# A change to a kernel

A Trainium2 kernel in raw Bass. Each change is traced through the code before it is run; then its result is given, and at the end why.

## The inputs

From the reference program:

~~~python
D_MODEL = 2048
BATCH = 1
SEQ = 256
DEPTH = 1
CTX_LEN = 256
GRID_W = 64
N_DIR = 2
D_MIX = D_MODEL
SSD_WIDTH = D_MIX // 2
GDN_WIDTH = D_MIX - SSD_WIDTH
SSD_HEAD_DIM = 64
SSD_HEADS = SSD_WIDTH // SSD_HEAD_DIM
SSD_GROUPS = 2
SSD_HEADS_PER_GROUP = SSD_HEADS // SSD_GROUPS
SSD_STATE = 128
SSD_CONV_DIM = SSD_WIDTH + 2 * SSD_GROUPS * SSD_STATE
GDN_HEAD_DIM = 128
GDN_HEADS = GDN_WIDTH // GDN_HEAD_DIM
GDN_CONV_DIM = 3 * GDN_WIDTH
CONV_K = 5
CHUNK = 128
EPS = 1e-6
OFF_XBC = D_MIX
OFF_DT = OFF_XBC + SSD_CONV_DIM
OFF_QKV = OFF_DT + N_DIR * SSD_HEADS
OFF_BETA = OFF_QKV + GDN_CONV_DIM
OFF_ALPHA = OFF_BETA + N_DIR * GDN_HEADS
IN_DIM = OFF_ALPHA + N_DIR * GDN_HEADS
DEPTH_2 = 2
ATTN_WIDTH = D_MODEL // 2
CONV_WIDTH = D_MODEL - ATTN_WIDTH
N_HEADS = 8
HEAD_DV = ATTN_WIDTH // N_HEADS
HEAD_DK = HEAD_DV // 2
N_CONV_GROUPS = 8
CONV_K_2 = 3
D_FF = 4 * D_MODEL
NUM_BUCKETS = 32
MAX_DISTANCE = 128
MAX_EXACT = NUM_BUCKETS // 2
Q_BLOCK = 128
NEG = -1e30
def setup_inputs(seed=0):
    out = dict(first_inputs(seed))
    for name, value in second_inputs(seed + 1).items():
        if name != "x":
            out[name + "_2"] = value
    return out
def setup_inputs(seed=0):
    import zlib
    import numpy as np
    out = dict(_drawn_inputs(seed))
    spreads = {}
    factors = {'conv_ssd_b': 4.064,
     'ssd_d': 2.739,
     'gdn_norm_w': 3.864,
     'q_norm_g_2': 7.083,
     'k_norm_g_2': 5.802,
     'lambda_q1_2': 2.673,
     'subln_g_2': 4.763}
    for name, (base, spread) in spreads.items():
        noise = np.random.default_rng([zlib.crc32(name.encode()), seed]).standard_normal(out[name].shape)
        drawn = base * np.exp(spread * noise) if base else spread * noise
        out[name] = jnp.asarray(drawn.astype(out[name].dtype))
    for name, factor in factors.items():
        out[name] = (out[name] * factor).astype(out[name].dtype)
    return out
~~~

## The kernel

This version passes the check below. Parts that the changes do not touch are left out, as marked.

~~~python
import math
import numpy as np
import concourse.bass as bass
from concourse import mybir
from contextlib import ExitStack
F32 = mybir.dt.float32
F32R = mybir.dt.float32r
ACT = mybir.ActivationFunctionType
ALU = mybir.AluOpType
AX = mybir.AxisListType
ds = bass.ds
P = 128
D = 2048
KT = D // P
L = 256
T = 512
C = T // P
ROW = 64
HG = 8
# ... lines 20 to 24 left out
LEVELS = 7
PACKED = 5
B32 = 32
# ... lines 28 to 35 left out
U_SMALL = 48 - N_GATE
U_GDN = U_SMALL + 1
U_BC = U_GDN + 4 * HG
# ... lines 39 to 45 left out
RAW = 4
# ... lines 47 to 52 left out
NATIVE = tuple(n for n in range(U_SMALL) if n % 4 == 2)
SPLIT = [n for n in range(U_SMALL + SPL) if n not in NATIVE]
# ... lines 55 to 57 left out
N_CONST = KEEP + (6 + 2 * LEVELS) * P
# ... lines 59 to 63 left out
                  ("conv2", LAYERS * HEADS * 3), ("qg", LAYERS), ("kg", LAYERS), ("subln", LAYERS),
                  ("lam", LAYERS * 4 * DK)):
    PAR[_name] = (_at, _w)
    _at += _w
# ... lines 68 to 75 stand in the diff
MLP_ORDER = (("up", 0), ("up", 1), ("down", 0), ("up", 2), ("down", 1), ("up", 3), ("down", 2), ("down", 3))
ORDER = (("up", 0), ("up", 1), ("down", 0), ("up", 2), ("down", 1), ("up", 3), ("down", 2), ("down", 3))
KINDS_G = ("raw", "cum", "beta", "kb", "end", "dec")
KINDS_S = ("raw", "cum", "dt", "dte", "dec")
ORDER = ((2, 3, 0, 1), (3, 2, 1, 0))
def constants():
    i, j = np.arange(P)[:, None], np.arange(P)[None, :]
    out = np.zeros((P, N_CONST), np.float32)
    def put(name, k, a):
        at = CONST[name] + k * P
        out[:, at:at + P] = a
# ... lines 87 to 92 left out
    for d in range(2):
        le = i <= j if d == 0 else i >= j
        lt = j < i if d == 0 else j > i
        put("tri", d, le)
        put("pos", d, np.where(lt, 0.0, BIG))
# ... lines 98 to 113 stand in the diff
    n = np.maximum(dist, 0)
    exact = BUCKETS // 2
    nf = np.maximum(n, exact).astype(np.float32)
    ratio = np.log(nf / np.float32(exact)) / np.float32(math.log(128 / exact))
    large = exact + (ratio * np.float32(BUCKETS - exact)).astype(np.int32)
    bucket = np.where(n < exact, n, np.minimum(large, BUCKETS - 1))
    bucket = np.where(dist < 0, BUCKETS, bucket)
    return (np.arange(BUCKETS + 1)[:, None] == bucket[None, :]).astype(np.float32)
def ada_group(g):
    return g // 2 + (4 if g % 2 == 0 else 0)
def stream_row(n):
    if not isinstance(n, int):
        return n + N_GATE
    if U_BC <= n < U_SSD:
        return U_BC + BC_ORDER[n - U_BC] + N_GATE
# ... lines 129 to 131 left out
class Unit:
    def __init__(self, c, i=0, groups=1):
        self.c, self.i, self.groups = c, i, groups
        self.n = c + i * (4 * groups)
        self.raw = c % RAW
        self.turn = c // RAW + i * groups
        self.bank = c % 2
# ... lines 139 to 141 left out
        self.split = self.n - (c - order) + 1
# ... lines 143 to 146 left out
    def ahead(self, k):
        return Unit(self.c + k, self.i, self.groups)
class Chain:
    def __init__(self, eng, sem):
        self.eng, self.sem, self.base, self.n = eng, sem, 0, 0
    def begin(self, i, per, start=0):
        self.before, self.per = self.base + self.n, per
        self.base, self.n = i * per + (self.before - start * per), 0
    def end(self, turns):
        assert self.n == self.per, f"{self.n} counted instructions in a turn, not {self.per}"
        self.base, self.n = self.before + turns * self.per, 0
    def add(self, instruction):
        instruction.then_inc(self.sem, 1)
        self.n += 1
        return self.base + self.n
    def wait(self, at=None):
        self.eng.wait_ge(self.sem, self.base + self.n if at is None else at)
    def link(self, instruction):
        self.add(instruction)
        self.wait()
def build(nc, stream, x_dram, const_dram, bucket_dram, par_dram, rel_dram, out_dram, scratch):
    ctx = ExitStack()
    with ctx:
# ... lines 170 to 173 left out
        def put(name, cols, dt=F32, at=None):
            if at is None:
                at = top["at"]
                top["at"] = at + 4 * cols
            assert at + 4 * cols <= 4 * 53200, (name, at + 4 * cols - 4 * 53200)
            assert at % 32 == 0, (name, at)
            return nc.alloc_sbuf_tensor_at(name, [P, cols], dt, offset=ARENA0 + at)
# ... lines 181 to 225 left out
        g_L = put("g_L", 8 * P)
        g_M = [put(f"g_M{j}", 8 * P) for j in range(2)]
        g_X = put("g_X", 8 * P)
        g_X32, g_U32, g_T32 = (g_X[:, k * 8 * B32:(k + 1) * 8 * B32] for k in range(3))
        g_U = put("g_U", 8 * P)
        g_T = put("g_T", 8 * P)
# ... lines 232 to 255 left out
        turned = put("turned", KT * L, at=shared)
# ... lines 257 to 280 left out
        psum = [ctx.enter_context(nc.psum_tensor(f"bank{k}", [P, 512], F32)) for k in range(8)]
        def K(name, k=0, w=P):
            at = CONST[name] + k * P
            return keep[:, at:at + w] if at < KEEP else masks[:, at - KEEP:at - KEEP + w]
# ... lines 285 to 287 left out
        IDENT, ONES = K("ident"), K("ones")
        EPS_C, QS_C, ONE_C, ZERO_C = (cols[:, k:k + 1] for k in range(4))
        raw_ready = [sem(f"raw_ready{r}") for r in range(RAW)]
        ld_x = [sem(f"ld_x{r}") for r in range(4)]
        gate_in = [sem(f"gate_in{r}") for r in range(2)]
        hi_ready, lo_ready, unit_done = sem("hi_ready"), sem("lo_ready"), sem("unit_done")
        names = """ld_par ld_masks ld_rel cols_set c_silu c_ready sq0 sq0_used x_sq x_sq_used ss1 rs1_ready coef_set shift_set
# ... lines 295 to 301 stand in the diff
            rel_mm rel_copy rel_out x_loaded ss_mm rs_ready h_hi_ready h_ready2 lam_e lam_d qk_f32 qk_sq rs_qk
            qk_ready qk_ss score_mm v_ready vt_mm vt_ready sc_ready p_exp p_ready pt_mm pt_ready
            av_mm av_sq av_ss av_rs attn_f32 attn_hi conv_f32 conv_hi yt_ready sx_upd relu_ready sq_relu hi_relu
            mlp_ready x_final out_done rel_set bias_ready dve_own act_own pool_own""".split()
        S = {n: sem(n) for n in names}
        def split_act(act, u):
            act.wait_ge(raw_ready[u.raw], (u.turn + 1) * 16)
            if u.frees is not None:
                act.wait_ge(unit_done, u.frees)
            act.copy(w_hi[u.slot][:], raw[u.raw][:]).then_inc(hi_ready, 1)
        def split_dve(dve, u):
            dve.wait_ge(hi_ready, u.split)
            dve.tensor_tensor(w_lo[u.slot][:], raw[u.raw][:], w_hi[u.slot][:], ALU.subtract).then_inc(lo_ready, 1)
        def unit_mm(pe, u, hi, lo, n, comes=None, order=None, part=(0, KT)):
            if part[0] == 0:
                pe.wait_ge(lo_ready, u.split)
# ... lines 318 to 336 left out
        def d3(ap, n):
            return ap.rearrange("p (a b) -> p a b", b=n)
        def rows4(ap):
            return ap.rearrange("p (r w) -> p r w", w=ROW + 2)[:, :, 0:ROW]
        def half_blocks(ap, level, d, which):
            w = 1 << level
            k = (d == 0) == (which == "new")
            return ap.rearrange("p (m two w) -> p m two w", two=2, w=w)[:, :, int(k)]
        def bc(ap2, n):
            return ap2.unsqueeze(2).broadcast_to([P, ap2.shape[1], n])
        def over(ap2, n):
            return ap2.unsqueeze(1).broadcast_to([P, n, ap2.shape[1]])
        block = ctx.enter_context(nc.Block())
        def tiles(eng, g, per, body, own=None):
# ... lines 351 to 361 left out
        def pairs(eng, head, per=0, own=None):
# ... lines 363 to 369 left out
            if own:
                own.end(HEADS // 2 - 1)
        @block.sync
        def _(sp):
            def load(n, r):
                at = stream_row(n)
                sp.dma_start(raw[r][:], stream[ds(at, 1) if not isinstance(at, int) else slice(at, at + 1)]
                             .rearrange("a p m -> p (a m)")).then_inc(raw_ready[r], 16)
            def free(n):
                if n in NATIVE:
                    sp.wait_ge(unit_done, n + 1)
                else:
                    sp.wait_ge(lo_ready, Unit(n).split)
            for n in range(RAW):
                load(n, n)
            for r in range(4):
                sp.dma_start(d3(xr[:, r * 4 * T:(r + 1) * 4 * T], T),
                             x_dram[r * 512:(r + 1) * 512, :].rearrange("(k p) t -> p k t", p=P)).then_inc(ld_x[r], 16)
            for n in range(RAW, U_SMALL + RAW):
                free(n - RAW)
                load(n, n % RAW)
            for begin, end in ((U_SMALL // RAW + 1, U_BC // RAW), ((U_LAYER + 12) // RAW, N_SEQ // RAW)):
                with sp.Fori(begin, end) as i:
                    for r in range(RAW):
                        sp.wait_ge(lo_ready, i * RAW + (r - RAW + 1 - len(NATIVE)))
                        load(i * RAW + r, r)
                if end == U_BC // RAW:
                    for n in range(end * RAW, (U_LAYER + 12) // RAW * RAW):
                        sp.wait_ge(lo_ready, n - RAW + 1 - len(NATIVE))
                        load(n, n % RAW)
                        if n == U_WOUT + 9:
                            sp.wait_ge(S["y_ready"], 4)
                            sp.dma_start(d3(x_res[:], L), x_dram[:, 0:L].rearrange("(k p) t -> p k t", p=P)).then_inc(S["x_loaded"], 16)
                        if n == U_LAYER + 7:
                            sp.wait_ge(S["flip_read"], 8)
                            sp.dma_start(scratch[1], bias[:]).then_inc(S["rel_out"], 16)
            for n in range(N_SEQ // RAW * RAW, N_SEQ):
                sp.wait_ge(lo_ready, n - RAW + 1 - len(NATIVE))
                load(n, n % RAW)
            for q in range(4):
                sp.wait_ge(S["x_final"], 4 * (q + 1))
                sp.dma_start(out_dram[q * 512:(q + 1) * 512, :].rearrange("(k p) t -> p k t", p=P),
                             d3(x_res[:, q * 4 * L:(q + 1) * 4 * L], L)).then_inc(S["out_done"], 16)
            sp.wait_ge(S["out_done"], 64)
            sp.wait_ge(S["rel_out"], 32)
        @block.gpsimd
        def _(pool):
# ... lines 417 to 431 left out
            with pool.Fori(0, HG) as i:
                pool.wait_ge(S["tok_used"], i + 1)
# ... lines 434 to 482 left out
        def _(pe):
            mm = pe.matmul
            def each(bank, pairs, w=P, at=0):
                for n, (lhs, rhs) in enumerate(pairs):
                    last = mm(psum[bank][:, at + n * w:at + (n + 1) * w], lhs, rhs, start=True, stop=True)
                return last
# ... lines 489 to 492 left out
            def blocks(buf, d, n=4):
                return [buf[:, (d * n + c) * P:(d * n + c + 1) * P] for c in range(n)]
# ... lines 495 to 497 left out
            mm(psum[5][0:16, 0:DIST], relb[0:BUCKETS + 1, :], onehot[0:BUCKETS + 1, :], start=True, stop=True).then_inc(S["rel_mm"], 1)
            def squares():
                pe.wait_ge(S["sq0_used"], KT)
                mm(psum[4][:], ONES, rs1[:], start=True, stop=True).then_inc(S["ss1"], 1)
# ... lines 502 to 517 left out
            def halves(u, out, q):
                for w, ready in ((w_hi, hi_ready), (w_lo, lo_ready)):
                    pe.wait_ge(ready, u.split)
# ... lines 521 to 539 left out
            turn(2, [sm_e[:, c * P:(c + 1) * P] for c in range(C)]).then_inc(S["sm_turned"], 1)
# ... lines 541 to 546 left out
            mm(d3(psum[4][:, 0:192], 48), ONES, log, start=True, stop=True).then_inc(S["sm_sums"], 1)
            first_unit(2)
            first_unit(3)
            def head(i):
                def ahead(j, k0, k1):
                    unit_mm(pe, Unit(U_GDN + 4 + j, i), u_hi3, u_lo3, T if j in (1, 2) else L, part=(k0, k1))
                pe.wait_ge(S["gw_ready"], i + 1)
                for d in range(2):
                    m = each(6 + d, [(g_w[:, d * 4 + c:d * 4 + c + 1].broadcast_to([P, P]), K("tri", d)) for c in range(C)])
                m.then_inc(S["g_rows"], 1)
                pe.wait_ge(S["sq_ready"], i + 1)
                mm(psum[2][:], ONES, g_X[:, 0:T], start=True, stop=True)
                mm(psum[3][:, 0:L], ONES, g_X[:, T:T + L], start=True, stop=True).then_inc(S["g_ss"], 1)
                ahead(0, 0, KT)
                pe.wait_ge(S["kn_ready"], i + 1)
                kn = [g_k[:, c * P:(c + 1) * P] for c in range(C)]
                each(2, [(k, k) for k in kn]).then_inc(S["gram"], 1)
                each(3, [(kn[c], g_q[:, c * P:(c + 1) * P]) for c in range(2)]).then_inc(S["gram"], 1)
                ahead(1, 0, 8)
                pe.wait_ge(S["u32_set"], i + 1)
                ahead(1, 8, 9)
                def tiles32(bank, w, lhs, rhs):
                    for b in range(8):
                        for g in range(P // B32):
# ... lines 571 to 614 stand in the diff
                        b = d * 4 + c
                        if step:
                            pe.wait_ge(S["s_ready"], i * 6 + (2 * (step - 1) + d + 2))
                            mm(psum[2 + d][:, P:2 * P], kn[c], g_S[:, d * P:(d + 1) * P], start=True, stop=True
                               ).then_inc(S["ks_mm"], 1)
                        if step >= 2:
                            a = d * 2 + c
# ... lines 622 to 628 stand in the diff
                        if step:
                            pe.wait_ge(S["r_ready"], i * 6 + (2 * (step - 1) + d + 2))
                            r = g_r[:, d * P:(d + 1) * P]
                        else:
# ... lines 633 to 639 stand in the diff
                        pe.wait_ge(S["vn_ready"], i * 8 + (2 * step + d + 1))
                        v = g_vn[:, d * P:(d + 1) * P]
                        if step < 3:
                            mm(psum[2 + d][:, 0:P], g_ke[:, b * P:(b + 1) * P], v, start=True, stop=True).then_inc(S["s_mm"], 1)
                        if step >= 2:
                            a = d * 2 + c
                            m = mm(psum[4][:, c * P:(c + 1) * P], v, g_A[:, a * P:(a + 1) * P],
                                   start=False, stop=(step == 3), skip_group_check=True)
                m.then_inc(S["o_mm"], 1)
                pe.wait_ge(S["osq_ready"], i + 1)
                mm(psum[5][:, 0:L], ONES, g_X[:, 0:L], start=True, stop=True).then_inc(S["oss"], 1)
# ... lines 651 to 657 left out
            for g in range(2):
                m = turn(2 + g, [s_bt[:, g * T + c * P:g * T + (c + 1) * P] for c in range(C)])
            for g in range(2):
                m = each(4, [(s_bt[:, g * T + c * P:g * T + (c + 1) * P], s_ct[:, g * L + c * P:g * L + (c + 1) * P])
# ... lines 662 to 669 left out
            for t in range(TS):
# ... lines 671 to 679 left out
                turn(2, [s_x[t % 2][:, c * P:(c + 1) * P] for c in range(C)]).then_inc(S["s_tok"], 1)
# ... lines 681 to 719 left out
            def flip(k):
                if k >= 5:
                    pe.wait_ge(S["flip_read"], k - 4)
                mm(psum[2 + k % 5][:], K("flip"), turned[:, k * 512:(k + 1) * 512], start=True, stop=True).then_inc(S["flip_mm"], 1)
# ... lines 724 to 758 left out
            for l in range(LAYERS):
# ... lines 760 to 771 left out
                def squares_sum(i, j):
                    pe.wait_ge(S["av_sq"], at(i, j))
                    mm(psum[7][:, L:2 * L], ONES, b_os[:], start=True, stop=True).then_inc(S["av_ss"], 1)
                def head(i, j):
# ... lines 776 to 788 left out
                    mm(psum[2][:], K("blk"), b_qs[:], start=True, stop=True).then_inc(S["qk_ss"], 1)
# ... lines 790 to 829 left out
        def _(act):
            own = Chain(act, S["act_own"])
            f = act.activation
            def root(out, in_, tmp, scale, last, bias=None):
                own.link(f(tmp, in_, ACT.Ln, bias=EPS_C, scale=scale))
# ... lines 835 to 841 stand in the diff
                m = act.copy(rows4(g_pad[j][:, 2:PADW]), d3(bank[:, 0:L], ROW))
# ... lines 843 to 849 stand in the diff
                m = f(d3(out[:, 0:L], ROW), rows4(g_acc[j][:, 0:264]), ACT.Silu)
                if j:
                    m = f(out[:, L:T], g_acc[j][:, 264:520], ACT.Silu)
                return m
            def squared():
                f(g_X[:, 0:T], g_k[:], ACT.Square)
                f(g_X[:, T:T + L], g_q[:], ACT.Square).then_inc(S["sq_ready"], 1)
            def head(i, more):
                u = Unit(U_GDN, i)
# ... lines 859 to 861 left out
                act.copy(gate, psum[z.bank][:, 0:L])
# ... lines 863 to 865 left out
                own.link(f(g_M[0][:, 0:T], psum[2][:], ACT.Ln, bias=EPS_C))
                f(g_M[0][:, T:T + L], g_M[0][:, T:T + L], ACT.Exp, bias=QS_C, scale=-0.5)
                f(g_M[0][:, 0:T], g_M[0][:, 0:T], ACT.Exp, scale=-0.5).then_inc(S["gr_ready"], 1)
                split_act(act, z.ahead(2))
                act.wait_ge(S["dpre"], i + 1)
                f(g_L[:], g_L[:], ACT.Exp, scale=-1.0)
                f(g_A[:], g_A[:], ACT.Exp)
                f(g_qd[:, 0:L], psum[6][:, 0:L], ACT.Exp)
# ... lines 874 to 895 stand in the diff
                        for b in range(8):
                            k = kind * 8 + b
                            m = act.mul(out[:, b * P:(b + 1) * P], psum[bank][:, b % 4 * P:(b % 4 + 1) * P], g_w[:, k:k + 1])
                        if level == 4:
                            m.then_inc(S["tok_used"], 1)
                act.wait_ge(S["aq_ready"], i + 1)
                for step in range(4):
                    for d in range(2):
                        act.wait_ge(S["vn_mm"], i * 8 + (2 * step + d + 1))
                        act.copy(g_vn[:, d * P:(d + 1) * P], psum[6 + d][:, 0:P]).then_inc(S["vn_ready"], 1)
                    if more and step in (0, 1):
                        silu(i, 1, 2 * step)
                    if step == 2:
                        f(gate, gate, ACT.Silu)
                act.wait_ge(S["o_mm"], i + 1)
                f(g_X[:, 0:L], psum[4][:, 0:L], ACT.Square).then_inc(S["osq_ready"], 1)
# ... lines 912 to 924 left out
            act.copy(d3(c4[:], 4)[:, :, 0:2], d3(cs[:], 2)).then_inc(S["c_silu"], 1)
# ... lines 926 to 937 left out
            def modulation_row(g):
                act.wait_ge(unit_done, 4 * g + 4)
                act.copy(mrow[g % 2][0:4, :], psum[6 + g % 2][0:4, :]).then_inc(S["mrow_ready"], 1)
# ... lines 941 to 972 left out
            act.copy(tm[:], psum[2][:]).then_inc(S["tm_ready"], 1)
# ... lines 974 to 992 left out
            def x_padded(u):
# ... lines 994 to 996 left out
                act.copy(s_pad[:, PADW:PADW + L], bank[:, L:T]).then_inc(S["sx_pad"], 1)
# ... lines 998 to 1022 left out
            act.copy(s_cb[:], psum[4][:]).then_inc(S["bc_tok"], 1)
# ... lines 1024 to 1030 left out
            def y_high(q):
                act.copy(a_hi[:, q * 1024:(q + 1) * 1024], x_res[:, q * 1024:(q + 1) * 1024]).then_inc(S["y_hi"], 1)
            for g in range(2):
                def tile(i, t, more):
                    act.wait_ge(S["s_pre"], i * 2 + (t + 1))
                    f(s_M[:], s_M[:], ACT.Exp)
                    f(s_C[:, 0:T], psum[3][:], ACT.Exp)
                    f(s_C[:, T:2 * T], psum[4][:], ACT.Exp).then_inc(S["s_exp"], 1)
                    if t == 4:
                        group_squares(0)
                    if t == 5:
                        group_root(0)
                    if more:
                        x_padded(Unit(U_SSD + 2 * t + 1, i))
                        x_silu(i, t + 1)
                        z_silu(i, t, Unit(U_SSD + 2 * t + 2, i))
                    else:
                        z_silu(i, t, Unit(U_SSD + 2 * t + 1, i))
# ... lines 1049 to 1080 left out
            def flipped(k):
                act.wait_ge(S["flip_mm"], k + 1)
                act.copy(bias[:, k * 512:(k + 1) * 512], psum[2 + k % 5][:]).then_inc(S["flip_read"], 1)
# ... lines 1084 to 1098 left out
            for l in range(LAYERS):
# ... lines 1100 to 1113 left out
                def pt_copy(i, j):
                    act.wait_ge(S["pt_mm"], at(i, j))
                    act.copy(b_pt[:], psum[6][:, 0:3 * P]).then_inc(S["pt_ready"], 1)
                def conv_high(i, j):
                    act.wait_ge(S["conv_f32"], at(i, j))
                    act.copy(a_hi[:, ds(i * (2 * L) + (HEADS + j) * L, L)], b_co[:]).then_inc(S["conv_hi"], 1)
# ... lines 1120 to 1125 left out
                def av_hi(i, j):
                    act.wait_ge(S["attn_f32"], at(i, j))
                    act.copy(a_hi[:, ds(i * (2 * L) + j * L, L)], b_o[:]).then_inc(S["attn_hi"], 1)
                def head(i, j):
# ... lines 1130 to 1148 left out
                    act.copy(b_vt[:], psum[5][:, 0:L]).then_inc(S["vt_ready"], 1)
# ... lines 1150 to 1165 left out
                for kind, q in MLP_ORDER:
                    def turn_(i, j):
                        u = Unit(c + j, i)
                        if kind == "up":
# ... lines 1170 to 1173 left out
                            act.copy(a_hi[:, ds(tile, L)], hbuf[:, (2 + j % 2) * L:(3 + j % 2) * L]).then_inc(S["hi_relu"], 1)
# ... lines 1175 to 1181 left out
        def _(dve):
            own = Chain(dve, S["dve_own"])
            tt, ts, stt = dve.tensor_tensor, dve.tensor_scalar, dve.scalar_tensor_tensor
# ... lines 1185 to 1200 left out
            tt(d3(c4[:], 4)[:, :, 2:4], d3(cs[:], 2), d3(c4[:], 4)[:, :, 0:2], ALU.subtract).then_inc(S["c_ready"], 1)
            dve.wait_ge(S["rel_mm"], 1)
            dve.tensor_copy(by_dist[0:16, :], psum[5][0:16, 0:DIST]).then_inc(S["rel_copy"], 1)
            def square_sum():
                for k in range(KT):
                    dve.wait_ge(S["sq0"], k + 1)
                    sq = xsq[:, (k % 2) * T:(k % 2 + 1) * T]
                    if k:
                        dve.wait_ge(S["sq0_used"], k)
                        tt(rs1[:], rs1[:], sq, ALU.add).then_inc(S["sq0_used"], 1)
                    else:
                        dve.tensor_copy(rs1[:], sq).then_inc(S["sq0_used"], 1)
            def coefs(p):
                dve.wait_ge(S["ada_cols"], 2 * p + 1)
                x = slice(32 + 8 * p, 40 + 8 * p)
                tt(d3(mods[:, x], 2), d3(psum[3][:, x], 2), bc(par("b_ada", 16 + 4 * p, 4), 2), ALU.add).then_inc(S["coef_set"], 1)
# ... lines 1217 to 1219 left out
            def shifts(p):
                dve.wait_ge(S["ada_cols"], 2 * p + 2)
                x = slice(8 * p, 8 * p + 8)
                tt(d3(mods[:, x], 2), d3(psum[5][:, x], 2), bc(par("b_ada", 4 * p, 4), 2), ALU.add).then_inc(S["shift_set"], 1)
# ... lines 1224 to 1272 left out
            tt(gend[:], gtot[:], gcum[:], ALU.subtract).then_inc(S["sm_cum"], 1)
# ... lines 1274 to 1297 left out
            dve.memset(g_r[:, P:2 * P], 0.0).then_inc(S["tok_used"], 1)
# ... lines 1299 to 1305 left out
            def head(i, more):
# ... lines 1307 to 1316 left out
                m.then_inc(S["dpre"], 1)
                dve.wait_ge(S["gr_ready"], i + 1)
                tt(g_q[:], g_q[:], g_M[0][:, T:T + L], ALU.mult)
                tt(g_k[:], g_k[:], g_M[0][:, 0:T], ALU.mult).then_inc(S["kn_ready"], 1)
                split_dve(dve, u.ahead(5))
                dve.wait_ge(S["dexp"], i + 1)
# ... lines 1323 to 1328 left out
                def half3(a, d):
                    return d3(a[:, d * 512:d * 512 + 512], P)
                def with_one(d):
                    return own.add(tt(half3(g_L, d), half3(g_L, d), over(IDENT, 4), ALU.add))
                def packed_mask(level):
                    at = CONST["level"] - KEEP
                    m = masks[:, at:at + 2 * LEVELS * P].rearrange("p (d r) -> p d r", d=2)[:, :, level * B32:(level + 1) * B32]
                    return m.unsqueeze(2).broadcast_to([P, 2, 4, B32])
                def packed(a):
                    return a.rearrange("p (d c j) -> p d c j", d=2, j=B32)
                def first_t32():
                    full = g_L[:].rearrange("p (d c j) -> p d c j", d=2, j=P)
                    for g in range(P // B32):
                        r = slice(g * B32, (g + 1) * B32)
                        m = tt(packed(g_T32)[r], full[r, :, :, r], packed_mask(0)[r], ALU.mult)
                    return own.add(m)
                def blocks32_to_full(out, src, d):
                    o = out[:, d * 512:d * 512 + 512].rearrange("p (c g j) -> p c g j", g=4, j=B32)
                    x = d3(src[:, d * P:(d + 1) * P], B32).unsqueeze(2).broadcast_to([P, 4, 4, B32])
                    k = d3(K("level", 2), B32).unsqueeze(1).broadcast_to([P, 4, 4, B32])
                    return tt(o, x, k, ALU.mult)
                l0 = decays(0)
                l1 = decays(1)
                own.wait(l0)
                with_one(0)
                own.wait(l1)
                own.wait(with_one(1))
# ... lines 1356 to 1371 stand in the diff
                            tt(g_A[:, d * L:(d + 1) * L], g_A[:, d * L:(d + 1) * L], psum[3][:, 0:L], ALU.mult)
                        for d in range(2):
                            m = tt(g_qd[:, d * L:(d + 1) * L], g_qd[:, d * L:(d + 1) * L], g_q[:], ALU.mult)
                        m.then_inc(S["aq_ready"], 1)
                    if level in SPLIT_AT:
                        split_dve(dve, u.ahead(SPLIT_AT[level]))
                    if level in CONV_AT:
                        (conv_head if more else conv_bc)(i, 1, CONV_AT[level])
# ... lines 1380 to 1395 stand in the diff
                        if step == 0:
                            m = dve.tensor_copy(s, add)
                        else:
                            m = stt(s, s, col(5, d, ORDER[d][step]), add, ALU.mult, ALU.add)
                        m.then_inc(S["s_ready"], 1)
                    for d in range(2):
                        c = ORDER[d][step + 1]
                        b = (d * 4 + c) * P
                        dve.wait_ge(S["ks_mm"], i * 6 + (2 * step + d + 1))
# ... lines 1405 to 1408 left out
                own.link(stt(g_vn[:], psum[4][:, 0:L], par("gdn_norm"), g_M[0][:, L:2 * L], ALU.mult, ALU.mult))
                z = x_res[:, ds(i * L + HG * L, L)]
                tt(z, z, g_vn[:], ALU.mult).then_inc(S["head_done"], 1)
# ... lines 1412 to 1414 left out
            split_dve(dve, Unit(U_GDN + 4))
# ... lines 1416 to 1431 left out
            def y_low(q, n):
                dve.wait_ge(S["y_hi"], n)
                x = slice(q * 1024, (q + 1) * 1024)
                tt(a_lo[:, x], x_res[:, x], a_hi[:, x], ALU.subtract).then_inc(S["y_ready"], 1)
            conv_tile(0, 0)
            dve.wait_ge(S["bc_tok"], 1)
            for g in range(2):
                def tile(i, t, more):
# ... lines 1440 to 1461 left out
                    for n in (1, 2):
                        own.wait()
# ... lines 1464 to 1491 left out
                    tt(z, z, s_y[:], ALU.mult).then_inc(S["tile_done"], 1)
# ... lines 1493 to 1502 left out
            dve.tensor_reduce(small[:, 16:20], d3(b_s[:, 0:4 * DK], DK), AX.X, ALU.add).then_inc(S["lam_d"], 1)
# ... lines 1504 to 1539 left out
            for k in range(KT):
                own.wait()
# ... lines 1542 to 1544 left out
                tt(x, x, hbuf[:, (k % 4) * L:(k % 4 + 1) * L], ALU.add).then_inc(S["sx_upd"], 1)
# ... lines 1546 to 1552 left out
            for l in range(LAYERS):
# ... lines 1554 to 1560 left out
                def conv_low(i, j):
                    dve.wait_ge(S["conv_hi"], at(i, j))
                    y = ds(i * (2 * L) + (HEADS + j) * L, L)
                    tt(a_lo[:, y], b_co[:], a_hi[:, y], ALU.subtract).then_inc(S["yt_ready"], 1)
                def attn_low(i, j):
                    dve.wait_ge(S["attn_hi"], at(i, j))
                    y = ds(i * (2 * L) + j * L, L)
                    tt(a_lo[:, y], b_o[:], a_hi[:, y], ALU.subtract).then_inc(S["yt_ready"], 1)
                def head(i, j):
# ... lines 1570 to 1603 left out
                    own.wait()
# ... lines 1605 to 1624 left out
                    tt(b_co[:], b_co[:], b_gb[:], ALU.mult).then_inc(S["conv_f32"], 1)
# ... lines 1626 to 1707 left out
        at, w = PAR[name]
# ... lines 1709 to 1749 left out
~~~

## The check

Each version is built for the chip and then run in the instruction-level simulator with its race detector on. The run must end, and the outputs must be finite and agree with the reference within bounds. A version can fail by a data race, a semaphore race, a deadlock, NaN or inf, wrong values, a read of memory that it has not written, or a refusal by the build. The simulator fills memory that was never written with NaN and refuses most reads of bytes that still belong to an earlier tile. The race detector takes semaphore waits and drains, with what follows from them, as order. Queue order serves between TensorE's matmuls and transposes, except in the row-tile case below; on another engine it does not order a compute instruction's write after an earlier compute instruction's read, whatever the distance. It also counts as data races, when nothing orders them, two engines on one PSUM bank and 32-partition quadrant, reads included; two matmuls from different row tiles of one tiling mode into one bank and quadrant; and two Pool instructions in which different Q7 cores both read or both write the same 16 partitions, the cores being counted from each operand's start partition. A wait on an engine's compute instruction covers its earlier compute instructions. Most reads of SBUF or PSUM bytes last written under another tensor's name are refused, padding included.

## Change 1, to the kernel above

~~~diff
--- before.py
+++ after.py
@@ -68,8 +68,9 @@
 N_PAR = _at
 PADW = 4 * (ROW + 2) + 2
 PADT = PADW + L + 2
-FILL_X = (None, (1, 9, 11), (1, 13, 15), (2, 1, 3), (2, 5, 7))
-FILL_U = (None, ((1, 11, 13),), ((1, 15, KT), (2, 0, 1)), ((2, 3, 5),), ((2, 7, 11),))
+FILL_X = (None, (1, 9, 11), (1, 13, 15), (2, 1, 3), (2, 5, 7), (2, 10, 12), (3, 0, 2))
+FILL_U = (None, ((1, 11, 13),), ((1, 15, KT), (2, 0, 1)), ((2, 3, 5),), ((2, 7, 10),), ((2, 12, KT),), ((3, 2, 3),))
+FILL_STEP = ((None, (3, 4)), ((4, 5), (5, 7)), ((7, 8), (8, 10)), ((10, 11), (11, 13)))
 SPLIT_AT = {2: 6, 5: 7}
 CONV_AT = {3: 0, 4: 1, 6: 2}
 FILL = {5: (2, 11, KT), 6: (3, 0, 2)}
@@ -98,16 +99,14 @@
         put("neg", d, np.where(le, 0.0, -BIG))
         for level in range(LEVELS):
             s = 1 << level
-            turned_mask = d if level == 0 else 1 - d
-            a, b = (i, j) if (d if level >= PACKED else turned_mask) == 0 else (j, i)
+            a, b = (i, j) if (d if level == 0 else 1 - d) == 0 else (j, i)
             off = (a // (2 * s) == b // (2 * s)) & (a // s % 2 == 1) & (b // s % 2 == 0)
-            mask = (i == j) - 1.0 * off
-            if level >= PACKED:
-                put("level", d * LEVELS + level, mask)
-            else:
+            if level < PACKED:
                 at = CONST["level"] + d * LEVELS * P + level * B32
-                out[:, at:at + B32] = np.tile(mask[0:B32, 0:B32], (P // B32, 1))
+                out[:, at:at + B32] = np.tile(((i == j) - 1.0 * off)[0:B32, 0:B32], (P // B32, 1))
         put("level", d * LEVELS + 2, i // B32 == j // B32)
+        put("level", d * LEVELS + 3, -1.0)
+        put("level", d * LEVELS + 4, -1.0)
     return out
 def bucket_rows():
     dist = 255 - np.arange(DIST)
@@ -295,7 +294,7 @@
             gate_used gate_mm mo_sq mo_sq_used
             mrow_ready ada_cols u_f32 u_hi u_ready sm_lin sm_soft sm_mul sm_beta sm_turned tm_ready sm_sums
             sm_cum sm_exp left pads_set pad_ready conv_done gw_ready g_rows g_ss sq_ready gr_ready kn_ready gram ks_mm r_ready
-            dpre dexp tok_used aq_ready x_mm xp_ready u32_set x32_mm x32_ready full_u uu_mm ut_ready nw_mm
+            dpre dexp tok_used aq_ready u32_set x32_mm x32_ready full_u uu_mm ut_ready nw_mm
             vn_mm vn_ready s_mm s_ready o_mm osq_ready oss o_rs head_done bc_ready b_turned
             bc_tok sx_pad sx_conv sx_ready sw_ready s_rows s_tok s_pre s_exp s_de_ready s_mc_ready st_mm h_ready
             y_mm z_ready scaled tile_done grp_sq grp_ss grp_rs y_hi y_ready gw_late acc_ready turned_ready flip_mm flip_read
@@ -571,44 +570,68 @@
                             r = slice(g * B32, (g + 1) * B32)
                             last = mm(psum[bank][r, b * w:(b + 1) * w], lhs(r, g, b), rhs(r, b), start=True, stop=True)
                     return last
-                for level in range(1, PACKED):
-                    tiles32(4, B32, lambda r, g, b: g_L[r, b * P + g * B32:b * P + (g + 1) * B32],
-                            lambda r, b: g_U32[r, b * B32:(b + 1) * B32]).then_inc(S["x32_mm"], 1)
+                def within32(level):
+                    return tiles32(4, B32, lambda r, g, b: g_L[r, b * P + g * B32:b * P + (g + 1) * B32],
+                                   lambda r, b: g_U32[r, b * B32:(b + 1) * B32])
+                def within32_new(level):
+                    return tiles32(6, B32 // 2, lambda r, g, b: g_T32[r, b * B32:(b + 1) * B32],
+                                   lambda r, b: half_blocks(g_X32[r, b * B32:(b + 1) * B32], level, b // 4, "new"))
+                def quarters32():
+                    for c in range(C):
+                        for g in (0, 2, 1, 3):
+                            b, o = (g % 2) * 4 + c, slice((g ^ 1) * B32, (g ^ 1) * B32 + B32)
+                            last = mm(psum[4][g * B32:(g + 1) * B32, c * B32:(c + 1) * B32], g_L[o, b * P + g * B32:b * P + (g + 1) * B32],
+                                      g_U32[o, b * B32:(b + 1) * B32], start=True, stop=True)
+                    return last
+                def quarters32_new():
+                    for c in range(C):
+                        x = slice(c * B32, (c + 1) * B32)
+                        for g in (0, 2, 1, 3):
+                            r, b = slice(g * B32, (g + 1) * B32), (g % 2) * 4 + c
+                            last = mm(psum[6][r, x], g_T32[r, b * B32:(b + 1) * B32], g_X32[r, x], start=True, stop=True)
+                        for g in (0, 3):
+                            r, o, b = slice(g * B32, (g + 1) * B32), slice((g ^ 1) * B32, (g ^ 1) * B32 + B32), (g % 2) * 4 + c
+                            last = mm(psum[6][o, P + c * B32:P + (c + 1) * B32], g_X32[r, x], g_T32[r, b * B32:(b + 1) * B32],
+                                      start=True, stop=True)
+                    return last
+                def halves64():
+                    for c in range(C):
+                        for d in range(2):
+                            r, o, at = slice(d * 64, d * 64 + 64), slice(64 - d * 64, P - d * 64), (d * 4 + c) * P
+                            last = mm(psum[4][r, L + c * 64:L + (c + 1) * 64], g_L[o, at + d * 64:at + d * 64 + 64],
+                                      g_U[o, at + 64 - d * 64:at + P - d * 64], start=True, stop=True)
+                    return last
+                def halves64_new():
+                    for c in range(C):
+                        for d in range(2):
+                            r, at = slice(d * 64, d * 64 + 64), (d * 4 + c) * P + d * 64
+                            last = mm(psum[6][r, L + c * 64:L + (c + 1) * 64], g_T[r, at:at + 64], g_X32[r, c * 64:(c + 1) * 64],
+                                      start=True, stop=True)
+                    return last
+                for level in range(1, LEVELS):
+                    m = within32(level) if level < PACKED else quarters32() if level == PACKED else halves64()
+                    m.then_inc(S["x32_mm"], 1)
                     j, k0, k1 = FILL_X[level]
                     ahead(j, k0, k1 - 1)
                     if level == 2:
                         pe.wait_ge(S["aq_ready"], i + 1)
                         turn(2, kn).then_inc(S["nw_mm"], 1)
                         turn(3, [g_v[:, c * P:(c + 1) * P] for c in range(C)]).then_inc(S["nw_mm"], 1)
-                    pe.wait_ge(S["x32_ready"], i * 4 + level)
+                    pe.wait_ge(S["x32_ready"], i * 6 + level)
+                    if level == 6:
+                        pe.wait_ge(S["ut_ready"], i * 8 + 6)
                     ahead(j, k1 - 1, k1)
-                    tiles32(6, B32 // 2, lambda r, g, b: g_T32[r, b * B32:(b + 1) * B32],
-                            lambda r, b: half_blocks(g_X32[r, b * B32:(b + 1) * B32], level, b // 4, "new")
-                            ).then_inc(S["uu_mm"], 1)
+                    m = within32_new(level) if level < PACKED else quarters32_new() if level == PACKED else halves64_new()
+                    m.then_inc(S["uu_mm"], 1)
                     for j, k0, k1 in FILL_U[level][:-1]:
                         ahead(j, k0, k1)
                     j, k0, k1 = FILL_U[level][-1]
                     ahead(j, k0, k1 - 1)
-                    if level < PACKED - 1:
+                    if level < 6:
                         pe.wait_ge(S["ut_ready"], i * 8 + level)
+                    if level == 6:
+                        pe.wait_ge(S["tok_used"], i + 2)
                     ahead(j, k1 - 1, k1)
-                for level in range(PACKED, LEVELS):
-                    for d in range(2):
-                        if level == PACKED:
-                            pe.wait_ge(S["full_u"], i * 2 + (d + 1))
-                        else:
-                            pe.wait_ge(S["ut_ready"], i * 8 + (4 + d + 1))
-                        each(4 + d, zip(blocks(g_L, d), blocks(g_U, d))).then_inc(S["x_mm"], 1)
-                    ahead(*FILL[level])
-                    if level == 5:
-                        pe.wait_ge(S["tok_used"], i + 2)
-                    for d in range(2):
-                        pe.wait_ge(S["xp_ready"], i * 4 + (2 * (level - PACKED) + d + 1))
-                        m = each(6 + d, [(t, half_blocks(x, level, d, "new")) for t, x in zip(blocks(g_T, d), blocks(g_X, d))], w=64)
-                        if level == 5:
-                            m = each(2 + d, [(x, half_blocks(t, level, d, "old"))
-                                             for t, x in zip(blocks(g_T, d), blocks(g_X, d))], w=64)
-                        m.then_inc(S["uu_mm"], 1)
                 for step in range(4):
                     for d in range(2):
                         c = ORDER[d][step]
@@ -622,7 +645,7 @@
                             mm(psum[4][:, c * P:(c + 1) * P], g_S[:, d * P:(d + 1) * P], g_qd[:, a * P:(a + 1) * P],
                                start=(step == 2 and d == 0), stop=False, skip_group_check=True)
                     if step:
-                        ahead(3, 3 * step + 1, 3 * step + 2)
+                        ahead(3, *FILL_STEP[step][0])
                     for d in range(2):
                         c = ORDER[d][step]
                         b = d * 4 + c
@@ -633,7 +656,7 @@
                             pe.wait_ge(S["ut_ready"], i * 8 + (6 + d + 1))
                             r = g_vb[:, b * P:(b + 1) * P]
                         mm(psum[6 + d][:, 0:P], g_U[:, b * P:(b + 1) * P], r, start=True, stop=True).then_inc(S["vn_mm"], 1)
-                    ahead(3, 3 * step + 2, 3 * step + 4)
+                    ahead(3, *FILL_STEP[step][1])
                     for d in range(2):
                         c = ORDER[d][step]
                         b = d * 4 + c
@@ -835,7 +858,9 @@
                 f(out, tmp, ACT.Exp, bias=ZERO_C if bias is None else bias, scale=-0.5).then_inc(S[last], 1)
             act.dma_start(keep[:], const_dram[:, 0:KEEP]).then_inc(S["ld_par"], 16)
             act.dma_start(pars[:, 0:N_PAR], par_dram).then_inc(S["ld_par"], 16)
-            def padded(u, j):
+            def quarter(a, g, d):
+                return d3(a[g * B32:(g + 1) * B32, d * 512:d * 512 + 512], P)[:, :, (g ^ 1) * B32:(g ^ 1) * B32 + B32]
+            def padded(u, j, split=True):
                 v = u.ahead(j)
                 act.wait_ge(unit_done, v.n + 1)
                 bank = psum[v.bank]
@@ -843,7 +868,8 @@
                 if j:
                     m = act.copy(g_pad[j][:, PADW:PADW + L], bank[:, L:T])
                 m.then_inc(S["pad_ready"], 1)
-                split_act(act, v.ahead(2))
+                if split:
+                    split_act(act, v.ahead(2))
             def silu(i, k, j):
                 out = (g_q, g_k, g_v)[j]
                 act.wait_ge(S["conv_done"], i * 3 + (k * 3 + j + 1))
@@ -874,22 +900,30 @@
                 f(g_qd[:, L:2 * L], psum[7][:, 0:L], ACT.Exp).then_inc(S["dexp"], 1)
                 padded(u.ahead(4), 0)
                 for level in range(1, LEVELS):
+                    act.wait_ge(S["uu_mm"], i * 6 + level)
                     if level < PACKED:
-                        act.wait_ge(S["uu_mm"], i * 8 + level)
                         for d in range(2):
                             m = act.copy(half_blocks(g_U32[:, d * P:(d + 1) * P], level, d, "new"),
                                          d3(psum[6][:, d * 64:(d + 1) * 64], 1 << level))
                         m.then_inc(S["ut_ready"], 1)
+                    elif level == PACKED:
+                        act.wait_ge(S["full_u"], i * 2 + 1)
+                        for g in (2, 1, 0, 3):
+                            m = act.copy(quarter(g_U, g, g % 2), d3(psum[6][g * B32:(g + 1) * B32, 0:P], B32))
+                        m.then_inc(S["ut_ready"], 1)
+                        act.wait_ge(S["full_u"], i * 2 + 2)
+                        for g in (1, 2):
+                            m = act.copy(quarter(g_T, g, 1 - g % 2), d3(psum[6][g * B32:(g + 1) * B32, P:2 * P], B32))
+                        m.then_inc(S["ut_ready"], 1)
+                        padded(u.ahead(4), 2, False)
                     else:
                         for d in range(2):
-                            act.wait_ge(S["uu_mm"], i * 8 + (4 + 2 * (level - PACKED) + d + 1))
-                            half = slice(d * 512, d * 512 + 512)
-                            m = act.copy(half_blocks(g_U[:, half], level, d, "new"), d3(psum[6 + d][:, 0:L], 1 << level))
-                            if level == 5:
-                                m = act.copy(half_blocks(g_T[:, half], level, d, "old"), d3(psum[2 + d][:, 0:L], 1 << level))
-                            m.then_inc(S["ut_ready"], 1)
-                    if level in (2, 5):
-                        padded(u.ahead(4), 1 if level == 2 else 2)
+                            r = slice(d * 64, d * 64 + 64)
+                            half = d3(g_U[r, d * 512:d * 512 + 512], P)[:, :, 64 - d * 64:P - d * 64]
+                            act.copy(half, d3(psum[6][r, L:2 * L], 64)).then_inc(S["ut_ready"], 1)
+                        split_act(act, u.ahead(8))
+                    if level == 2:
+                        padded(u.ahead(4), 1)
                     if level in (3, 4):
                         out, kind, bank = ((g_ke, 3, 2), (g_vb, 2, 3))[level - 3]
                         act.wait_ge(S["nw_mm"], i * 2 + (level - 2))
@@ -1356,16 +1390,18 @@
                 own.wait(first_t32())
                 dve.transpose(g_U32, g_T32).then_inc(S["u32_set"], 1)
                 for level in range(1, LEVELS):
+                    dve.wait_ge(S["x32_mm"], i * 6 + level)
                     if level < PACKED:
-                        dve.wait_ge(S["x32_mm"], i * 4 + level)
                         tt(packed(g_X32), packed(psum[4][:, 0:8 * B32]), packed_mask(level), ALU.mult).then_inc(S["x32_ready"], 1)
                     else:
-                        for d in range(2):
-                            dve.wait_ge(S["x_mm"], i * 4 + (2 * (level - PACKED) + d + 1))
-                            if level == PACKED and d == 1:
-                                own.wait(full_t)
-                            tt(half3(g_X, d), d3(psum[4 + d][:], P), over(K("level", (1 - d) * LEVELS + level), 4), ALU.mult
-                               ).then_inc(S["xp_ready"], 1)
+                        k, w = ((0, P), (L, L))[level - PACKED]
+                        tt(g_X32[:, 0:w], psum[4][:, k:k + w], K("level", 3, w), ALU.mult).then_inc(S["x32_ready"], 1)
+                    if level == PACKED:
+                        blocks32_to_full(g_U, g_U32, 0)
+                        blocks32_to_full(g_U, g_U32, 1).then_inc(S["full_u"], 1)
+                        own.wait(turned)
+                        full_t = own.add(blocks32_to_full(g_T, g_T32, 1))
+                        blocks32_to_full(g_T, g_T32, 0).then_inc(S["full_u"], 1)
                     if level == 1:
                         dve.wait_ge(S["gram"], i * 2 + 2)
                         for d in range(2):
@@ -1380,16 +1416,13 @@
                     if level < PACKED:
                         dve.wait_ge(S["ut_ready"], i * 8 + level)
                         if level == PACKED - 1:
-                            for d in range(2):
-                                blocks32_to_full(g_U, g_U32, d).then_inc(S["full_u"], 1)
-                            own.link(dve.transpose(g_T32, g_U32))
-                            blocks32_to_full(g_T, g_T32, 0)
-                            full_t = own.add(blocks32_to_full(g_T, g_T32, 1))
+                            turned = own.add(dve.transpose(g_T32, g_U32))
                         else:
                             dve.transpose(g_T32, g_U32)
                 for step in range(3):
                     if step == 0:
                         dve.wait_ge(S["gw_late"], i + 1)
+                        own.wait(full_t)
                     for d in range(2):
                         dve.wait_ge(S["s_mm"], i * 6 + (2 * step + d + 1))
                         s, add = g_S[:, d * P:(d + 1) * P], psum[2 + d][:, 0:P]
~~~

### Trace

1. Hunks in order.
- `FILL_X`, `FILL_U`, `FILL_STEP`: the schedule of unit matmuls now runs through levels 5 and 6.
- `constants`: only packed masks are kept for levels below 5. Constant -1.0 blocks go into level slots 3 and 4 of direction 0.
- Semaphore names: `x_mm` and `xp_ready` are dropped.
- PE: new `quarters32`, `quarters32_new`, `halves64`, `halves64_new` on banks 4 and 6. One loop covers levels 1 to 6, and the step fills come from the table.
- ACT: helper `quarter`, `padded(..., split)`, new copies out of bank 6 into `g_U` and `g_T`, and `uu_mm` at six per head.
- DVE: levels 5 and 6 write `g_X32`. The expansions to `g_U` and `g_T` move to level 5, and `own.wait(full_t)` moves to step 0.

2. Fill ranges. Unit 2 runs (0,1), (1,3), (3,5), (5,7), (7,10), (10,12), (12,16). Unit 3 runs (0,2), (2,3), then the steps (3,4), (4,5), (5,7), (7,8), (8,10), (10,11), (11,13). These are contiguous and end at 13, where the old code's last step, `3 * 3 + 4`, also ended. `FILL_STEP[0][0]` is None but is only used under `if step`. The fills lose nothing.

3. Masks. Packed masks take columns 0 to 5*32 = 160 of direction 0's level area. Level slot 2 covers 256 to 384 and slots 3 and 4 cover 384 to 640. `K("level", 3, L)` spans exactly slots 3 and 4, all -1.0. Direction 1 begins at 7*128. No overlap, and `put` writes every byte read.

4. Semaphore totals per head. `x32_mm`: six increments, and DVE waits `i * 6 + level`. `x32_ready`: six, and PE waits `i * 6 + level`. `uu_mm`: six, matching ACT. `ut_ready`: levels 1 to 4 give 1 to 4, level 5 gives 5 and 6, level 6 gives 7 and 8, so eight per head. `full_u`: two per head, waited as `i * 2 + 1` and `i * 2 + 2`. Every count matches on head 0 and on a middle head.

5. Could levels 5 and 6 deadlock? At level 5 DVE waits `x32_mm` 5, which PE issues after `ut_ready` 4. DVE increments `x32_ready` 5 and then makes `g_U` and `g_T`. PE waits `x32_ready` 5 and increments `uu_mm` 5. ACT then waits `uu_mm` 5 and `full_u`, and increments `ut_ready` 5 and 6. PE waits 5, issues `halves64`, waits `x32_ready` 6 and `ut_ready` 6, and issues `halves64_new`. No cycle shows. The `own` chain's per-head constant sits in left-out lines; nothing is rested on it.

6. Operand shapes. `quarter` gives [32, 4, 32], and `d3(psum[6][g * B32:(g + 1) * B32, 0:P], B32)` is [32, 4, 32]. The level-6 half gives [64, 4, 64], against `d3(psum[6][r, L:2 * L], 64)`, also [64, 4, 64]. The DVE `tt` has one PSUM input, which the Trainium skill's PSUM page permits. The shapes agree.

7. Row and column tiles in `quarters32`. For g = 0 the operands lie on partitions 32 to 63 and the output on 0 to 31, so row tile 1 and column tile 0. For g = 1 it is row tile 0, column tile 1; g = 2 and g = 3 swap likewise. Each quadrant of bank 4 therefore gets one row tile in this call. Against level 4's `within32`, where quadrant g came from row tile g, PE has waited on `x32_ready` 4, which DVE raises after waiting on `x32_mm` 4. That pair is ordered.

8. Row tiles in `quarters32_new`, with c = 0. The first inner loop issues `mm(psum[6][r, x], g_T32[r, ...], g_X32[r, x], ...)` for g = 0, 2, 1, 3, so quadrant g of bank 6 is written from row tile g. The second inner loop, `for g in (0, 3)`, writes `psum[6][o, P + c * B32:...]` with `o` starting at `(g ^ 1) * B32`, from operands on `r`.
- g = 0: row tile 0 writes quadrant 1 of bank 6, columns 128 to 159.
- g = 3: row tile 3 writes quadrant 2 of bank 6, columns 128 to 159.
Quadrant 1 was written just before by g = 1 from row tile 1, and quadrant 2 by g = 2 from row tile 2. All have K = 32 and M = 32, one tiling mode.

9. Does anything order those pairs? Between the g = 1 matmul and the g = 0 matmul of the second loop stands only the g = 3 matmul of the first loop. There is no `wait_ge` in the function, and the only increment is on its last matmul. At c = 1 the roles alternate again, with row tile 1 following row tile 0 on quadrant 1. Disjoint columns do not help: the Trainium skill's PSUM page states that different row tiles may not access one bank at the same time, that software must synchronise them, and that such writes into one bank and quadrant were measured to raise the collision. The check takes queue order between TensorE instructions except across row tiles. This is a race on every head.

10. ACT reads of bank 6 at level 5. ACT waits `uu_mm` 5, on the last matmul, and the check lets a wait on an engine's compute instruction cover its earlier compute instructions. PE next writes bank 6 in `halves64_new`, after waiting `ut_ready` 6, which ACT raises after its last `g_T` copy. Ordered.

11. ACT reads of bank 6 at level 6. The d = 0 copy reads partitions 0 to 63 and increments `ut_ready` to 7; the d = 1 copy reads partitions 64 to 127 of the same bank 6, columns 256 to 511, and increments it to 8. At step 0, d = 0, PE executes `pe.wait_ge(S["ut_ready"], i * 8 + (6 + d + 1))`, that is 7, then `mm(psum[6 + d][:, 0:P], ...)`, which writes all four quadrants of bank 6.

12. Is the d = 1 copy finished by then? The value 7 covers only the d = 0 copy. The other late waits of PE, `ut_ready` 6 and `tok_used` `i + 2`, precede or do not depend on the d = 1 copy: in ACT's code the `tok_used` increment comes in the `level == 4` branch. So PE may write quadrants 2 and 3 of bank 6 while ACT still reads them. In the removed code the two directions used banks 6 and 7 with one count each; sharing bank 6 takes that separation away. This is a second race.

13. Remaining DVE order. `turned` is added after the level-4 transpose and waited before `g_T32` is read. `full_t` is waited at step 0, while ACT's `g_T` copies wait `full_u` 2, on the later expansion. `g_U32` is read by DVE after `ut_ready` 4. Nothing further is found here.

14. Weighing. Counts, shapes and masks hold, so a hang, a refusal or wrong data is not indicated. Two unordered bank accesses remain: different row tiles into quadrants 1 and 2 of bank 6 in `quarters32_new`, certain on every schedule and met first, and PE's first `vn` matmul against ACT's second level-6 copy from bank 6. The forecast is a data race on PSUM bank 6 in the first GDN head.

Verdict before the run: it fails with a data race (chance of passing: 4 in 100).

### Result

The version failed with a data race.

~~~text
PsumBankConflict: PSUM bank conflict (core 0): PE WRITE(bank6) and the earlier PE WRITE(bank6) both use PSUM bank 6, partitions 32-63, and nothing orders them: the earlier instruction is PE instruction #936 and engine PE is only synchronized with PE instructions through #927. PSUM collision: two Tensor Engine matmuls from different row tiles (stationary operands at SBUF partitions 32 and 0, tiling mode 32x32) write the same PSUM bank quadrant (partitions 32-63 and 32-63) without ordering. The PE array runs different row tiles of one tiling mode concurrently; on trn2 this is NRT error 1004 (PSUM_COLLISION) at 4 or more fp32 columns per matmul and silently wrong sums at 1-2 columns.
Prior Instruction I-1966 :  PE Matmult out=[dt.float32@bank6_set+16384:[[512, 32], [1, 32]]] in=[dt.float32@g_X_104_set+32768:[[1024, 32], [1, 32]], dt.float32@g_X_104_set+33408:[[1024, 32], [1, 32]]] start_tensor_calc=True stop_tensor_calc=True tile_size=(32, 32) tile_position=(32, 32) 
Current Instruction I-1968 :  PE Matmult out=[dt.float32@bank6_set+16512:[[512, 32], [1, 32]]] in=[dt.float32@g_X_104_set+512:[[1024, 32], [1, 32]], dt.float32@g_X_104_set:[[1024, 32], [1, 32]]] start_tensor_calc=True stop_tensor_calc=True tile_size=(32, 32) tile_position=(0, 32) 
~~~

## Trying a fix

Steps 8 and 9: the earlier write, tile_position (32, 32), is g = 1 of the first inner loop; the current one, (0, 32), is g = 0 of the second, both on bank 6, partitions 32-63. Step 12's race on the same bank is mended too.

~~~diff
--- before.py
+++ after.py
@@ -592,5 +592,5 @@
                         for g in (0, 3):
                             r, o, b = slice(g * B32, (g + 1) * B32), slice((g ^ 1) * B32, (g ^ 1) * B32 + B32), (g % 2) * 4 + c
-                            last = mm(psum[6][o, P + c * B32:P + (c + 1) * B32], g_X32[r, x], g_T32[r, b * B32:(b + 1) * B32],
+                            last = mm(psum[5][o, P + c * B32:P + (c + 1) * B32], g_X32[r, x], g_T32[r, b * B32:(b + 1) * B32],
                                       start=True, stop=True)
                     return last
@@ -654,5 +654,5 @@
                             r = g_r[:, d * P:(d + 1) * P]
                         else:
-                            pe.wait_ge(S["ut_ready"], i * 8 + (6 + d + 1))
+                            pe.wait_ge(S["ut_ready"], i * 8 + 8)
                             r = g_vb[:, b * P:(b + 1) * P]
                         mm(psum[6 + d][:, 0:P], g_U[:, b * P:(b + 1) * P], r, start=True, stop=True).then_inc(S["vn_mm"], 1)
@@ -914,5 +914,5 @@
                         act.wait_ge(S["full_u"], i * 2 + 2)
                         for g in (1, 2):
-                            m = act.copy(quarter(g_T, g, 1 - g % 2), d3(psum[6][g * B32:(g + 1) * B32, P:2 * P], B32))
+                            m = act.copy(quarter(g_T, g, 1 - g % 2), d3(psum[5][g * B32:(g + 1) * B32, P:2 * P], B32))
                         m.then_inc(S["ut_ready"], 1)
                         padded(u.ahead(4), 2, False)
~~~

Bank 5 is free since the change, up to the head's final sum, which follows `osq_ready` from ACT. Each of its quadrants 1 and 2 gets one row tile, and bank 6 keeps row tile g on quadrant g. Waiting for count 8 puts both ACT copies before the first `vn` matmul, and no count changes. The risk is a left-out reader of bank 5 or a later fault in the new order; passing is likely. Chance of passing: 85 in 100.

The patched version passed the check.

The pass confirms that the bank 6 conflict is gone; the patched version was not run on a chip. The patch cures the fault. The wait for `ut_ready` 8, which no run tested alone, gives up the overlap of the first `vn` matmul with ACT's second level-6 copy; sending direction 1 of `halves64_new` to bank 7 would be another place. That bank 5 is free rests partly on left-out lines, where other users of the bank could stand; the run reported no conflict there.

## Why change 1 failed

The rule is the Trainium skill's, on its PSUM page, and the check's: different row tiles of one tiling mode writing one bank and quadrant need order, whatever their columns. Before the change, level 5 used 128-row matmuls and put its second product in banks 2 and 3. Step 12 rests on the rule for two engines, reads included.

A chip would meet this fault too: each matmul of the first fault has 32 fp32 columns, and error 1004 is stated from 4 columns up. The failing version was not run on a chip.

The trace in hindsight. The forecast of a data race on bank 6 was right, and steps 8 and 9 decided it.

Step 1 is incomplete in "level slots 3 and 4 of direction 0": `put("level", d * LEVELS + 3, -1.0)` and its neighbour stand in the loop over d, so slots 10 and 11 get them too. Step 3 is false in "`put` writes every byte read": the packed masks are written by `out[:, at:at + B32] = np.tile(...)`.

The second fault, of steps 11 and 12, follows from the printed lines, but no run shows it. The patched version lacks it: PE waits for `ut_ready` `i * 8 + 8` before its first `vn` matmul writes bank 6.

To carry over. When a change packs small matmuls into tiles of the PE array, such as 32x32 or 64x64, list for each PSUM bank and quadrant the row tile of every writer. Where two different row tiles of one tiling mode write the same bank and quadrant, they need order between them, such as a semaphore wait, or a change that takes the pair apart, such as separate banks or quadrants, whatever columns they use.
